# A change to a kernel

A Trainium2 kernel in Tile for eight cores. Each change is traced through the code before it is run; then its result is given, and at the end why.

## The inputs

From the reference program:

~~~python
D_MODEL = 1024
BATCH = 1
SEQ = 1024
DEPTH = 1
ATT_HEADS = 6
ATT_HEAD_DIM = 64
ATT_WIDTH = ATT_HEADS * ATT_HEAD_DIM
IDX_HEADS = 4
IDX_DIM = 64
TOPK_MAX = 256
QBLOCK = 32
POOL_GROUPS = 4
POOL_GROUP_DIM = 64
POOL_WIDTH = POOL_GROUPS * POOL_GROUP_DIM
POOL_WINDOWS = (2, 4, 8, 16)
GLA_HEADS = 4
GLA_DK = 48
GLA_DV = 96
GLA_KEY_WIDTH = GLA_HEADS * GLA_DK
GLA_VAL_WIDTH = GLA_HEADS * GLA_DV
GLA_GATE_RANK = 16
GLA_TAU = 16.0
GLA_CHUNK = 64
MIX_WIDTH = ATT_WIDTH + POOL_WIDTH + GLA_VAL_WIDTH
EPS = 1e-6
IN_SPLITS = (
    ATT_WIDTH, ATT_WIDTH, ATT_WIDTH, ATT_WIDTH,
    IDX_HEADS * IDX_DIM, IDX_DIM, IDX_HEADS,
    POOL_WIDTH, POOL_WIDTH,
    GLA_KEY_WIDTH, GLA_KEY_WIDTH, GLA_VAL_WIDTH,
    GLA_GATE_RANK, GLA_VAL_WIDTH,
)
IN_WIDTH = sum(IN_SPLITS)
kernel_name = "hybrid_dsa_pool_gla_parallel"
_drawn_inputs = setup_float32
def setup_float32(seed: int = 0) -> dict:
    key = jax.random.key(0)
    ks = jax.random.split(key, 12)
    f32 = jnp.float32
    x = jax.random.normal(ks[0], (BATCH, SEQ, D_MODEL), f32)
    norm_g = 1.0 + 0.05 * jax.random.normal(ks[1], (DEPTH, D_MODEL), f32)
    w_in = jax.random.normal(ks[2], (DEPTH, D_MODEL, IN_WIDTH), f32) * D_MODEL ** -0.5
    att_q_gain = 1.0 + 0.05 * jax.random.normal(ks[3], (DEPTH, ATT_HEAD_DIM), f32)
    att_k_gain = 1.0 + 0.05 * jax.random.normal(ks[4], (DEPTH, ATT_HEAD_DIM), f32)
    pool_w = jax.random.normal(ks[5], (DEPTH, POOL_GROUPS, POOL_GROUP_DIM, POOL_GROUP_DIM), f32) * POOL_GROUP_DIM ** -0.5
    pool_scale = 1.0 + 0.1 * jax.random.normal(ks[6], (DEPTH, POOL_WIDTH), f32)
    gla_w_gate = jax.random.normal(ks[7], (DEPTH, GLA_GATE_RANK, GLA_KEY_WIDTH), f32) * GLA_GATE_RANK ** -0.5
    gla_b_gate = 0.1 * jax.random.normal(ks[8], (DEPTH, GLA_KEY_WIDTH), f32)
    gla_out_gain = 1.0 + 0.05 * jax.random.normal(ks[9], (DEPTH, GLA_DV), f32)
    w_out = jax.random.normal(ks[10], (DEPTH, MIX_WIDTH, D_MODEL), f32) * MIX_WIDTH ** -0.5
    return {"x": x, "norm_g": norm_g, "w_in": w_in, "att_q_gain": att_q_gain,
            "att_k_gain": att_k_gain, "pool_w": pool_w, "pool_scale": pool_scale,
            "gla_w_gate": gla_w_gate, "gla_b_gate": gla_b_gate,
            "gla_out_gain": gla_out_gain, "w_out": w_out}
def setup_float32(seed=0):
    import zlib
    import numpy as np
    out = dict(_drawn_inputs(seed))
    spreads = {}
    factors = {'att_q_gain': 8.0,
     'att_k_gain': 8.0,
     'gla_b_gate': 3.658,
     'gla_out_gain': 3.138,
     'pool_scale': 3.318}
    for name, (base, spread) in spreads.items():
        noise = np.random.default_rng([zlib.crc32(name.encode()), seed]).standard_normal(out[name].shape)
        drawn = base * np.exp(spread * noise) if base else spread * noise
        out[name] = __import__('jax').numpy.asarray(drawn.astype(out[name].dtype))
    for name, factor in factors.items():
        out[name] = (out[name] * factor).astype(out[name].dtype)
    return out
def setup_inputs():
    return {k: jnp.asarray(v).astype(jnp.bfloat16) for k, v in setup_float32(0).items()}
~~~

## The kernel

This version passes the check below.

~~~python
import numpy as np
import concourse.bass as bass
import concourse.tile as tile
from concourse import mybir, masks
from concourse.kernels.custom_comms.operand import DstId, remote_transfer
from concourse.libnrt import (
    TRN2_NUM_CORES_PER_NODE,
    PhysicalAddress,
    get_dma_mask_from_physical,
    logical_to_physical_core_id,
)
DBG = ()
BF = mybir.dt.bfloat16
F32 = mybir.dt.float32
ALU = mybir.AluOpType
ACT = mybir.ActivationFunctionType
AX = mybir.AxisListType
GROUPS = [list(range(8))]
NEG = -1.0e30
NBIS = 11
EPS = 1e-6
WINDOWS = (2, 4, 8, 16)
def input_shard_spec():
    return {"x": (None, ("core_a", "core_b", "hbm"), None)}
def _tables():
    import ml_dtypes
    bf = ml_dtypes.bfloat16
    p = np.arange(128)
    small = np.zeros((8, 128, 91), np.float32)
    band = np.zeros((8, 128, 8, 128), np.float32)
    for c in range(8):
        t = c * 128 + p
        small[c, :, 0] = t
        small[c, :, 1] = np.where(t < 256, -1e29, 3e38)
        below = 1.001 / np.sqrt(np.maximum(t - 254.0, 1.0))
        width = below + 1.001 / 16
        small[c, :, 74] = width / 2 - below
        small[c, :, 75:91] = width[:, None] * 2.0 ** -(np.arange(16) + 1.0)
        for cp in range(8):
            small[c, :, 2 + cp] = 0.0 if cp < c else NEG
            for j in range(8):
                small[c, :, 10 + cp * 8 + j] = 1.0 if cp < j < c else 0.0
        for g, w in enumerate(WINDOWS):
            for tt in range(128):
                cnt = min(c * 128 + tt + 1, w)
                for s in range(tt - w + 1, tt + 1):
                    if s >= 0:
                        band[c, s, g, tt] += 1.0 / cnt
                    elif c > 0:
                        band[c, 128 + s, 4 + g, tt] += 1.0 / cnt
                band[c, tt, g, tt] -= 1.0
    s = p[:, None]
    t = p[None, :]
    mats = np.zeros((128, 4, 128), np.float32)
    mats[:, 0] = ((s <= t).astype(np.float32) - (s <= 63)) / 16
    mats[:, 1] = (s <= t) / 16.0
    mats[:, 2] = -mats[:, 0]
    mats[:, 3] = (s > t) / 16.0
    tri = (s <= t).astype(np.float32)
    return small, band.astype(bf), mats, tri.astype(bf)
def _routes(node_id_4):
    phys = [logical_to_physical_core_id(lg, node_id_4, trn_type="TRN2") for lg in range(TRN2_NUM_CORES_PER_NODE)]
    res = {}
    for lg, ps in enumerate(phys):
        root = phys[lg - lg % 8]
        res[ps] = (lg % 8, root, get_dma_mask_from_physical(ps, root) & 0xFFFF)
    return res
def kernel(tc, ins, outs):
    nc = tc.nc
    V, S, G, T = nc.vector, nc.scalar, nc.gpsimd, nc.tensor
    x_in = ins["x"][0]
    w_in = ins["w_in"][0]
    w_out = ins["w_out"][0]
    out = outs[0][0]
    small_np, band_np, mats_np, tri_np = _tables()
    small_d = nc.inline_tensor(small_np, name="smalltab")
    band_d = nc.inline_tensor(band_np, name="bandtab")
    mats_d = nc.inline_tensor(mats_np, name="matstab")
    tri_d = nc.inline_tensor(tri_np, name="tritab")
    E = mybir.EngineType
    with tc.sbuf_pool(name="sb", bufs=1) as sb, tc.psum_pool(name="ps", bufs=1) as ps, \
            tc.manual_schedule(engines={E.PE, E.Activation, E.DVE, E.SP}):
        def t_(shape, dt, name):
            return sb.tile(shape, dt, name=name)
        def big(dt=F32, shape=(128, 1024)):
            return ps.tile(list(shape), dt, name="bigp", tag="bigp", bufs=3)
        def sml(shape, dt=F32):
            return ps.tile(list(shape), dt, name="smlp", tag="smlp", bufs=2)
        def dbg(name, ap, dt=None):
            if name in DBG:
                d = nc.dram_tensor("dbg_" + name, list(ap.shape), dt or F32)
                nc.sync.dma_start(out=d[:], in_=ap)
        xrow = t_([128, 1024], BF, "xrow")
        nc.sync.dma_start(out=xrow[:], in_=x_in)
        gcol = t_([128, 8], BF, "gcol")
        nc.scalar.dma_start(out=gcol[:], in_=ins["norm_g"][0].rearrange("(k p) -> p k", p=128))
        def wtile(n, name):
            return sb.tile([128, 8, n], BF, name=name, tag=name)
        def wload(w, o, c0, n):
            nc.sync.dma_start(out=w[:, :, o:o + n], in_=w_in[:, c0:c0 + n].rearrange("(k p) c -> p k c", p=128))
        w_idx = wtile(324, "w_idx")
        wload(w_idx, 0, 1536, 324)
        w_gg = wtile(16, "w_gg")
        wload(w_gg, 0, 3140, 16)
        wg = t_([17, 192], BF, "wg")
        nc.sync.dma_start(out=wg[0:16, :], in_=ins["gla_w_gate"][0])
        nc.sync.dma_start(out=wg[16:17, :], in_=ins["gla_b_gate"][0].rearrange("(o c) -> o c", o=1))
        w_k = wtile(384, "w_k")
        wload(w_k, 0, 384, 384)
        pid = nc.gpsimd.partition_id()
        small = t_([128, 91], F32, "small")
        G.dma_start(out=small[:], in_=small_d[bass.ds(pid, 1), :, :].rearrange("a p f -> (a p) f"))
        band = t_([128, 8, 128], BF, "band")
        G.dma_start(out=band[:], in_=band_d[bass.ds(pid, 1), :, :, :].rearrange("a p g f -> (a p) g f"))
        qg = t_([128, 1], BF, "qg")
        kg = t_([128, 1], BF, "kg")
        for half in range(2):
            nc.sync.dma_start(out=qg[half * 64:half * 64 + 64, :], in_=ins["att_q_gain"][0].rearrange("(d o) -> d o", o=1))
            nc.sync.dma_start(out=kg[half * 64:half * 64 + 64, :], in_=ins["att_k_gain"][0].rearrange("(d o) -> d o", o=1))
        zeros = t_([128, 512], BF, "zeros")
        V.memset(zeros[:], 0.0)
        ones_f = t_([128, 1], F32, "ones_f")
        V.memset(ones_f[:], 1.0)
        warm = t_([128, 1], F32, "warm")
        S.activation(warm[:], ones_f[:], ACT.Exp)
        ident = t_([128, 128], BF, "ident")
        with tc.high_priority():
            masks.make_identity(nc, ident[:])
        iota = sb.tile([128, 1024], F32, name="iota", tag="iota")
        G.iota(iota[:], pattern=[[1, 1024]], base=0, channel_multiplier=0, allow_small_or_imprecise_dtypes=True)
        neg8 = t_([128, 8], F32, "neg8")
        V.memset(neg8[:], -1e38)
        iota8 = t_([128, 8], F32, "iota8")
        G.tensor_copy(iota8[:], iota[:, 0:8])
        half = t_([128, 1], F32, "half")
        V.memset(half[:], 0.5)
        mhalf = t_([128, 8], F32, "mhalf")
        V.memset(mhalf[:], -0.5)
        pw = t_([128, 2, 128], BF, "pw")
        V.memset(pw[:], 0.0)
        kv = t_([128, 774], BF, "kv")
        vview = kv[:, 384:774].rearrange("p (h d) -> p h d", h=6)
        V.memset(vview[:, :, 64:65], 1.0)
        qT = t_([128, 3, 2, 128], BF, "qT")
        V.memset(qT[:], 0.0)
        ggr = t_([128, 32], BF, "ggr")
        V.memset(ggr[:], 1.0)
        glog = t_([128, 4, 64], F32, "glog")
        G.memset(glog[:], 0.0)
        qk_t = t_([128, 4, 4, 64], BF, "qk_t")
        G.memset(qk_t[:], 0.0)
        ktT = t_([128, 4, 128], BF, "ktT")
        G.memset(ktT[:], 0.0)
        A = t_([128, 4, 128], BF, "A")
        G.memset(A[:], 0.0)
        sin_b = t_([128, 2, 2, 96], BF, "sin_b")
        G.memset(sin_b[:], 0.0)
        gst = t_([128, 326], F32, "gst")
        G.memset(gst[:, 194:198], 0.0)
        gcf = t_([128, 8], F32, "gcf")
        V.tensor_copy(gcf[:], gcol[:])
        def warm_pe(n, o=None):
            o = big() if o is None else o
            for _ in range(n):
                T.matmul(o[:, 0:512], zeros[:, 0:128], zeros[:], start=True, stop=True)
        warm_pe(5)
        junk = sb.tile([128, 1024], BF, name="junk", tag="junk")
        ssq = t_([128, 1], F32, "ssq")
        rstd = t_([128, 1], F32, "rstd")
        hr = t_([128, 1], F32, "hr")
        rsc = t_([128, 1], F32, "rsc")
        r64 = t_([128, 1], F32, "r64")
        xh = t_([128, 8, 128], BF, "xh")
        xl = t_([128, 8, 128], BF, "xl")
        tps = []
        for q in range(2):
            tp = sml([128, 4, 128], BF)
            tps.append(tp)
            for kk in range(4):
                k = q * 4 + kk
                T.transpose(tp[:, kk, :], xrow[:, k * 128:(k + 1) * 128], ident[:])
        warm_pe(5)
        xg = sb.tile([128, 8, 128], F32, name="xg", tag="su")
        for q in range(2):
            ks = slice(q * 4, q * 4 + 4)
            V.tensor_tensor(xg[:, ks, :], tps[q][:], gcf[:, ks].unsqueeze(2).to_broadcast([128, 4, 128]), ALU.mult)
            S.copy(xh[:, ks, :], xg[:, ks, :])
        for q in range(2):
            ks = slice(q * 4, q * 4 + 4)
            V.tensor_sub(xl[:, ks, :], xg[:, ks, :], xh[:, ks, :])
        S.activation(junk[:], xrow[:], ACT.Square, accum_out=ssq[:])
        with tc.high_priority():
            G.tensor_scalar(ssq[:], ssq[:], 1.0 / 1024, EPS, ALU.mult, ALU.add)
            G.tensor_tensor(rstd[:], ssq[:], mhalf[:, 0:1], ALU.pow)
        V.tensor_scalar(hr[:], rstd[:], 0.5, None, ALU.mult)
        V.tensor_scalar(rsc[:], rstd[:], 48 ** -0.5, None, ALU.mult)
        V.scalar_tensor_tensor(r64[:], rstd[:], 1.0 / 64, rstd[:], ALU.mult, ALU.mult)
        def pj(o, w, c0, n, xs, first, last):
            for k in range(8):
                T.matmul(o, xs[:, k, :], w[:, k, c0:c0 + n], start=(first and k == 0), stop=(last and k == 7))
        def proj(o, w, c0, n):
            pj(o, w, c0, n, xh, True, True)
        def gather(dst, src, pat, stream=None):
            with tc.collective(replica_groups=GROUPS, shared_outs=[dst], sems=1, stream=stream) as cc:
                (recv,) = cc.sems
                inc = cc.remote_dma_broadcast_einops(dst, src, remote_sem=recv, repeat=pat)
                cc.wait_inc(recv, inc, acquire=[dst])
        pik = big(shape=(128, 68))
        piq_ = big()
        pj(pik[:], w_idx, 256, 68, xh, True, False)
        pj(piq_[:, 0:256], w_idx, 0, 256, xh, True, False)
        pj(pik[:], w_idx, 256, 68, xl, False, True)
        ikf = t_([128, 64], F32, "ikf")
        V.tensor_scalar(ikf[:], pik[:, 0:64], rstd[:], None, ALU.mult)
        ikr = t_([128, 128], BF, "ikr")
        V.tensor_copy(ikr[:, 0:64], ikf[:])
        V.tensor_sub(ikr[:, 64:128], ikf[:], ikr[:, 0:64])
        iw = t_([128, 4], F32, "iw")
        pj(piq_[:, 0:256], w_idx, 0, 256, xl, False, True)
        pgg = sml([128, 16])
        proj(pgg[:], w_gg, 0, 16)
        S.activation(ggr[:, 0:16], pgg[:], ACT.Copy, scale=rstd[:])
        tpg = sml([32, 128], BF)
        T.transpose(tpg[:], ggr[:], ident[:])
        tpk = sml([128, 128], BF)
        T.transpose(tpk[:], ikr[:], ident[:])
        ggT = t_([32, 128], BF, "ggT")
        S.copy(ggT[:], tpg[:])
        pgz = sml([128, 192])
        T.matmul(pgz[:], ggT[0:17, :], wg[:], start=True, stop=True)
        gab = t_([128, 192], F32, "gab")
        gmn = t_([128, 192], F32, "gmn")
        ikT = t_([128, 128], BF, "ikT")
        V.tensor_copy(ikT[:], tpk[:])
        S.copy(iw[:], pik[:, 64:68])
        ikall = t_([128, 8, 128], BF, "ikall")
        with tc.high_priority():
            gather(ikall[:], ikT[:], "R p f -> S p R f")
        w_v = wtile(384, "w_v")
        V.tensor_copy(w_v[0:1, 0, 0:1], ikT[0:1, 0:1])
        wload(w_v, 0, 768, 384)
        w_gla = wtile(768, "w_gla")
        wload(w_gla, 0, 2372, 768)
        w_q = wtile(384, "w_q")
        wload(w_q, 0, 0, 384)
        w_puz = wtile(512, "w_puz")
        wload(w_puz, 0, 1860, 512)
        mats = t_([128, 4, 128], F32, "mats")
        nc.sync.dma_start(out=mats[:], in_=mats_d[:])
        triones = t_([128, 1024], BF, "triones")
        G.memset(triones[:, 128:1024], 1.0)
        tri = triones[:, 0:128]
        nc.sync.dma_start(out=tri, in_=tri_d[:])
        w_z = wtile(768, "w_z")
        wload(w_z, 0, 1152, 384)
        wload(w_z, 384, 3156, 384)
        for e in range(2):
            nc.sync.dma_start(out=pw[e * 64:e * 64 + 64, :, e * 64:e * 64 + 64],
                              in_=ins["pool_w"][0].rearrange("(j e) c d -> e c j d", e=2)[e])
        mixs = t_([128, 2], BF, "mixs")
        nc.sync.dma_start(out=mixs[:], in_=ins["pool_scale"][0].rearrange("(k p) -> p k", p=128))
        ogain = t_([128, 96], BF, "ogain")
        nc.sync.dma_start(out=ogain[:], in_=ins["gla_out_gain"][0].partition_broadcast(128))
        iqr = t_([128, 4, 2, 2, 64], BF, "iqr")
        piq = piq_[:, 0:256].rearrange("p (h d) -> p h d", h=4)
        for dup in range(2):
            S.copy(iqr[:, :, 0, dup, :], piq)
        for dup in range(2):
            V.tensor_sub(iqr[:, :, 1, dup, :], piq, iqr[:, :, 0, dup, :])
        S.activation(gab[:], pgz[:], ACT.Abs)
        S.copy(gmn[:], pgz[:])
        G.tensor_scalar(gmn[:], gmn[:], 0.0, None, ALU.min)
        S.activation(gab[:], gab[:], ACT.Exp, scale=-1.0)
        S.activation(gab[:], gab[:], ACT.Ln, bias=1.0)
        G.tensor_tensor(glog[:, :, 0:48], gmn[:].rearrange("p (h d) -> p h d", h=4), gab[:].rearrange("p (h d) -> p h d", h=4), ALU.subtract)
        iqT = t_([128, 8, 128], BF, "iqT")
        pkv = big()
        for k in range(4):
            T.matmul(pkv[:, 0:384], xh[:, k, :], w_k[:, k, :], start=(k == 0), stop=False)
        for q in range(2):
            tpq = sml([128, 4, 128], BF)
            for i in range(4):
                T.transpose(tpq[:, i, :], iqr[:, 2 * q + i // 2, i % 2, :, :].rearrange("p a d -> p (a d)"), ident[:])
            V.tensor_copy(iqT[:, q * 4:q * 4 + 4, :], tpq[:])
        for k in range(4, 8):
            T.matmul(pkv[:, 0:384], xh[:, k, :], w_k[:, k, :], start=False, stop=(k == 7))
        ksq = t_([128, 6, 64], F32, "ksq")
        S.activation(ksq[:].rearrange("p h d -> p (h d)"), pkv[:, 0:384], ACT.Square)
        cneg = sb.tile([128, 1024], F32, name="cneg", tag="cneg")
        V.tensor_scalar(cneg[:], iota[:], small[:, 0:1], NEG, ALU.is_gt, ALU.mult)
        qkg = t_([128, 1], F32, "qkg")
        V.scalar_tensor_tensor(qkg[:], qg[:], 0.125, kg[:], ALU.mult, ALU.mult)
        km = t_([128, 6], F32, "km")
        V.reduce_sum(km[:], ksq[:], axis=AX.X)
        V.tensor_scalar(km[:], km[:], r64[:], EPS, ALU.mult, ALU.add)
        with tc.high_priority():
            G.tensor_tensor(km[:], km[:], mhalf[:, 0:6], ALU.pow)
        kr = t_([128, 6, 64], BF, "kr")
        score = t_([128, 1024], F32, "score")
        ikflat = ikall[:].rearrange("p r f -> p (r f)")
        sps = {}
        def s_mm(h):
            sps[h] = sp = big()
            for c in range(2):
                for l in range(2):
                    T.matmul(sp[:, c * 512:(c + 1) * 512], iqT[:, 2 * h + l, :], ikflat[:, c * 512:(c + 1) * 512], start=(l == 0), stop=(l == 1))
        rls = {}
        def s_relu(h):
            rls[h] = sb.tile([128, 1024], F32, name="rl", tag="rl", bufs=3)
            S.activation(rls[h][:], sps[h][:], ACT.Relu)
        su = sb.tile([128, 1024], F32, name="su", tag="su")
        def s_acc(h):
            if h == 0:
                V.tensor_scalar(su[:], rls[h][:], iw[:, 0:1], None, ALU.mult)
            else:
                V.scalar_tensor_tensor(su[:], rls[h][:], iw[:, h:h + 1], su[:], ALU.mult, ALU.add)
        s_mm(0)
        s_mm(1)
        s_relu(0)
        s_relu(1)
        s_acc(0)
        s_mm(2)
        s_relu(2)
        s_acc(1)
        s_mm(3)
        s_relu(3)
        s_acc(2)
        for k in range(8):
            T.matmul(pkv[:, 512:896], xh[:, k, :], w_v[:, k, :], start=(k == 0), stop=(k == 7))
        S.activation(warm[:], ones_f[:], ACT.Exp)
        s_acc(3)
        ssc = t_([128, 1], F32, "ssc")
        S.activation(junk[:], su[:], ACT.Square, accum_out=ssc[:])
        sroot = t_([128, 1], F32, "sroot")
        with tc.high_priority():
            G.tensor_tensor(sroot[:], ssc[:], half[:], ALU.pow)
        V.tensor_add(score[:], su[:], cneg[:])
        V.tensor_scalar(km[:], km[:], rstd[:], None, ALU.mult)
        V.tensor_tensor(kr[:], pkv[:, 0:384].rearrange("p (h d) -> p h d", h=6), km[:].unsqueeze(2).to_broadcast([128, 6, 64]), ALU.mult)
        F = {}
        def p_k():
            F["tpk3"] = tpk3 = sml([128, 3, 128], BF)
            for j in range(3):
                T.transpose(tpk3[:, j, :], kr[:, 2 * j:2 * j + 2, :].rearrange("p h d -> p (h d)"), ident[:])
        def f_v():
            S.activation(vview[:, :, 0:64], pkv[:, 512:896].rearrange("p (h d) -> p h d", h=6), ACT.Copy, scale=rstd[:])
            S.copy(kv[:, 0:384].rearrange("p (j f) -> p j f", j=3), F["tpk3"][:])
            with tc.high_priority():
                gather(KV[:], kv[:], "R p f -> S p R f")
        KV = t_([128, 8, 774], BF, "KV")
        zz = sb.tile([128, 1024], BF, name="zz", tag="bh", bufs=2)
        sgn = t_([128, 1], F32, "sgn")
        G.tensor_scalar(zz[:], score[:], 0.0, None, ALU.is_equal)
        KT = KV[:, :, 0:384]
        VA = KV[:, :, 384:774]
        dbg("score", score[:])
        gqk = t_([128, 2, 192], F32, "gqk")
        gv = t_([128, 4, 96], BF, "gv")
        def p_g():
            F["pg"] = pg = big()
            proj(pg[:, 512:896], w_gla, 0, 384)
            proj(pg[:, 0:384], w_gla, 384, 384)
        def f_gq():
            S.activation(gqk[:, 0, :], F["pg"][:, 512:704], ACT.Copy, scale=rsc[:])
            S.activation(gqk[:, 1, :], F["pg"][:, 704:896], ACT.Copy, scale=rstd[:])
        def f_sign():
            S.activation(junk[:], score[:], ACT.Sign, accum_out=sgn[:])
            with tc.high_priority():
                G.tensor_scalar(qb[:], sgn[:], 2.0 ** -101, 256.0 * 2.0 ** -100, ALU.mult, ALU.add)
        def f_gv():
            S.activation(gv[:].rearrange("p h d -> p (h d)"), F["pg"][:, 0:384], ACT.Copy, scale=rstd[:])
        eb = t_([128, 4, 192], F32, "eb")
        def p_mats():
            F["pb"] = pb = big()
            for m in range(4):
                o0 = (m // 2) * 512 + (m % 2) * 192
                T.matmul(pb[:, o0:o0 + 192], mats[:, m, :], glog[:, :, 0:48], start=True, stop=True)
        def f_eb():
            S.activation(eb[:].rearrange("p (b m) f -> p b (m f)", b=2), F["pb"][:].rearrange("p (b f) -> p b f", b=2)[:, :, 0:384], ACT.Exp)
            with tc.high_priority():
                for m in (3, 2, 0, 1):
                    G.tensor_tensor(qk_t[:, m, :, 0:48], gqk[:, m // 2, :].rearrange("p (h d) -> p h d", h=4), eb[:, m, :].rearrange("p (h d) -> p h d", h=4), ALU.mult)
        def p_state():
            F["pS"] = pS = sml([128, 196])
            for h in range(4):
                j, e = h // 2, h % 2
                T.matmul(pS[e * 64:e * 64 + 64, j * 96:j * 96 + 96], qk_t[:, 3, h, :], gv[:, h, :], start=True, stop=True)
            for j in range(2):
                T.matmul(pS[:, 192 + j:193 + j], glog[:, 2 * j:2 * j + 2, :], ones_f[:], start=True, stop=True)
        def f_state():
            pS = F["pS"]
            S.copy(gst[:, 0:192], pS[:, 0:192])
            S.activation(gst[:, 192:194], pS[:, 192:194], ACT.Copy, scale=1.0 / 16)
        GS = t_([128, 8, 326], F32, "GS")
        def f_gsgather():
            with tc.high_priority():
                gather(GS[:], gst[:], "R p f -> S p R f")
        qkT = t_([128, 2, 2, 128], BF, "qkT")
        def p_qkt():
            F["tpt"] = tpt = sml([128, 6, 128], BF)
            for i in range(3):
                for j in range(2):
                    T.transpose(tpt[:, (4, 0, 2)[i] + j, :], qk_t[:, (2, 0, 1)[i], 2 * j:2 * j + 2, :].rearrange("p h d -> p (h d)"), ident[:])
        def f_qkt():
            tpt = F["tpt"]
            ktv = ktT[:].rearrange("p (j e) f -> p j e f", e=2)
            for e in range(2):
                S.copy(ktv[e * 64:e * 64 + 64, :, e, :], tpt[e * 64:e * 64 + 64, 4:6, :])
        def f_qkt2():
            S.copy(qkT[:].rearrange("p i j f -> p (i j) f"), F["tpt"][:, 0:4, :])
        def p_A():
            F["pA"] = pA = sml([128, 4, 128])
            for h in range(4):
                j, e = h // 2, h % 2
                T.matmul(pA[0:64, h, :], ktT[:, h, 0:64], qkT[:, 0, j, :], start=True, stop=True)
                T.matmul(pA[64:128, h, 64:128], ktT[:, h, 64:128], qkT[:, 0, j, 64:128], start=True, stop=True)
        def f_A():
            pA = F["pA"]
            V.tensor_tensor(A[0:64, :, :], pA[0:64, :, :], tri[0:64, :].unsqueeze(1).to_broadcast([64, 4, 128]), ALU.mult)
            V.tensor_tensor(A[64:128, :, 64:128], pA[64:128, :, 64:128], tri[64:128, 64:128].unsqueeze(1).to_broadcast([64, 4, 64]), ALU.mult)
        qs = t_([128, 384], F32, "qs")
        qsq = t_([128, 6, 64], F32, "qsq")
        qm = t_([128, 6], F32, "qm")
        qr = t_([128, 6, 64], BF, "qr")
        def p_q():
            F["pqu"] = pqu = big()
            proj(pqu[:, 0:384], w_q, 0, 384)
        def p_pu():
            proj(F["pqu"][:, 512:768], w_puz, 0, 256)
        def f_q():
            S.copy(qs[:], F["pqu"][:, 0:384])
            with tc.high_priority():
                G.tensor_tensor(qsq[:].rearrange("p h d -> p (h d)"), qs[:], qs[:], ALU.mult)
        def f_q2():
            V.reduce_sum(qm[:], qsq[:], axis=AX.X)
            with tc.high_priority():
                G.tensor_scalar(qm[:], qm[:], r64[:], EPS, ALU.mult, ALU.add)
                G.tensor_tensor(qm[:], qm[:], mhalf[:, 0:6], ALU.pow)
                G.tensor_scalar(qm[:], qm[:], rstd[:], None, ALU.mult)
                G.tensor_tensor(qr[:], qs[:].rearrange("p (h d) -> p h d", h=6), qm[:].unsqueeze(2).to_broadcast([128, 6, 64]), ALU.mult)
        def p_qT():
            F["tpq3"] = tpq3 = sml([128, 3, 128], BF)
            for j in range(3):
                T.transpose(tpq3[:, j, :], qr[:, 2 * j:2 * j + 2, :].rearrange("p h d -> p (h d)"), ident[:])
        def f_qT():
            tpq3 = F["tpq3"]
            for e in range(2):
                S.activation(qT[e * 64:e * 64 + 64, :, e, :], tpq3[e * 64:e * 64 + 64, :, :], ACT.Copy, scale=qkg[e * 64:e * 64 + 64, :])
        pu = gst[:, 198:326].bitcast(BF)
        def f_pu():
            S.activation(pu, F["pqu"][:, 512:768], ACT.Copy, scale=rstd[:])
        th = sb.tile([128, 1024], F32, name="th", tag="cneg")
        gate = t_([128, 1024], BF, "gate")
        def p_pz():
            F["pgt"] = pgt = big()
            proj(pgt[:, 384:512], w_puz, 256, 128)
            proj(pgt[:, 512:640], w_puz, 384, 128)
        def p_az():
            proj(F["pgt"][:, 0:384], w_z, 0, 384)
        def p_gz():
            proj(F["pgt"][:, 640:1024], w_z, 384, 384)
        zc = sb.tile([128, 1024], F32, name="zc", tag="iota")
        gzo = t_([128, 4, 96], BF, "gzo")
        azg = t_([128, 384], BF, "azg")
        def f_tanh():
            S.activation(th[:], F["pgt"][:], ACT.Tanh, scale=hr[:])
            S.copy(zc[:], F["pgt"][:])
            G.tensor_tensor(th[:, 384:640], th[:, 384:640], zc[:, 384:640], ALU.mult)
            G.tensor_tensor(gate[:, 384:640], th[:, 384:640], zc[:, 384:640], ALU.add)
        def v_az():
            V.scalar_tensor_tensor(azg[:], th[:, 0:384], 1.0, zc[:, 0:384], ALU.add, ALU.mult)
        def v_gz():
            V.scalar_tensor_tensor(gate[:, 640:1024], th[:, 640:1024], 1.0, zc[:, 640:1024], ALU.add, ALU.mult)
            G.tensor_tensor(gzo[:], gate[:, 640:1024].rearrange("p (h d) -> p h d", h=4), ogain[:].unsqueeze(1).to_broadcast([128, 4, 96]), ALU.mult)
        pre = sb.tile([128, 1024], F32, name="pre", tag="rl", bufs=3)
        zT = sb.tile([128, 8, 128], BF, name="zT", tag="pT", bufs=2)
        qb = t_([128, 1], F32, "qb")
        quota = t_([128, 1], F32, "quota")
        score2 = sb.tile([128, 1024], F32, name="score2", tag="su")
        def p_zero():
            F["tpz"] = tpz = sml([128, 8, 128], BF)
            for r in range(8):
                T.transpose(tpz[:, r, :], zz[:, r * 128:(r + 1) * 128], ident[:])
        def f_zero():
            S.copy(zT[:], F["tpz"][:])
        def p_cnt():
            F["cnt"] = cnt = big()
            for r in range(8):
                for c0, c1 in ((r * 128, 512), (max(512, r * 128), 1024)):
                    if c0 < c1:
                        T.matmul(cnt[:, c0:c1], zT[:, r, :], triones[:, c0 - r * 128:c1 - r * 128], start=(r == 0), stop=(r == (3 if c1 == 512 else 7)))
        def f_zero2():
            S.activation(quota[:], F["cnt"][:, 1023:1024], ACT.Identity, scale=-(2.0 ** -101), bias=qb[:])
            S.activation(pre[:], F["cnt"][:], ACT.Relu, scale=2.0 ** -100, bias=quota[:])
            with tc.high_priority():
                G.tensor_tensor(score2[:], score[:], pre[:], ALU.subtract)
        y = t_([128, 1024], BF, "y")
        yT = t_([128, 8, 128], BF, "yT")
        hsel = t_([128, 256], BF, "hsel")
        mixf = t_([128, 2], F32, "mixf")
        plT = t_([128, 2, 128], BF, "plT")
        GSv = GS[:, :, 0:192].rearrange("p r (j f) -> p r j f", j=2)
        wx = t_([128, 2, 8, 8], F32, "wx")
        wl = t_([128, 2, 8], F32, "wl")
        gsc = t_([128, 7, 2, 96], F32, "gsc")
        om = t_([128, 4], F32, "om")
        og = t_([128, 4, 96], BF, "og")
        osq = t_([128, 4, 96], BF, "osq")
        ysc = t_([128, 256], F32, "ysc")
        osc = t_([128, 4, 96], F32, "osc")
        prev = (pid + 7) % 8
        def g_halo():
            G.tensor_copy(hsel[96:128, :], GS[96:128, bass.ds(prev, 1), 198:326].bitcast(BF).rearrange("p a f -> p (a f)"))
        def g_wl():
            for j in range(2):
                G.tensor_tensor(wx[:, j], small[:, 10:74].rearrange("p (a b) -> p b a", a=8),
                                GS[:, :, 192 + j:193 + j].to_broadcast([128, 8, 8]), ALU.mult)
            for n in (4, 2, 1):
                G.tensor_tensor(wx[:, :, 0:n], wx[:, :, 0:n], wx[:, :, n:2 * n], ALU.add)
            G.tensor_tensor(wl[:], wx[:, :, 0], small[:, 2:10].unsqueeze(1).to_broadcast([128, 2, 8]), ALU.add)
        def g_carry():
            S.activation(wl[:], wl[:], ACT.Exp)
            for j in range(2):
                G.tensor_tensor(gsc[:, :, j, :], GSv[:, 0:7, j, :], wl[:, j, 0:7].unsqueeze(2).to_broadcast([128, 7, 96]), ALU.mult)
            G.tensor_tensor(gsc[:, 0:3], gsc[:, 0:3], gsc[:, 3:6], ALU.add)
            G.tensor_tensor(gsc[:, 0], gsc[:, 0], gsc[:, 6], ALU.add)
            G.tensor_tensor(gsc[:, 1], gsc[:, 1], gsc[:, 2], ALU.add)
            for e in range(2):
                G.tensor_tensor(sin_b[e * 64:e * 64 + 64, :, e, :], gsc[e * 64:e * 64 + 64, 0], gsc[e * 64:e * 64 + 64, 1], ALU.add)
        def g_pool():
            pp = sml([128, 2, 128])
            for j in range(2):
                for e in range(2):
                    g = 2 * j + e
                    o_ = pp[e * 64:e * 64 + 64, j, :]
                    T.matmul(o_, pu[:, g * 64:g * 64 + 64], band[:, g, :], start=True, stop=False)
                    T.matmul(o_, hsel[96:128, g * 64:g * 64 + 64], band[96:128, 4 + g, :], start=False, stop=True)
            S.copy(plT[:], pp[:])
        def g_pool2():
            pyb = sml([128, 256])
            for j in range(2):
                T.matmul(pyb[:, j * 128:(j + 1) * 128], plT[:, j, :], pw[:, j, :], start=True, stop=True)
            S.activation(ysc[:, 0:256], pyb[:], ACT.Copy, scale=hr[:])
            G.tensor_tensor(y[:, 384:640], ysc[:, 0:256], gate[:, 384:640], ALU.mult)
        def g_O():
            F["pO"] = pO = sml([128, 4, 96])
            for h in range(4):
                j, e = h // 2, h % 2
                T.matmul(pO[:, h, :], A[:, h, :], gv[:, h, :], start=True, stop=False)
                T.matmul(pO[:, h, :], qkT[:, 1, j, :], sin_b[:, j, e, :], start=False, stop=True)
            for h in range(4):
                S.activation(osq[:, h, :], pO[:, h, :], ACT.Square, accum_out=om[:, h:h + 1])
            S.copy(osc[:], pO[:])
            G.tensor_tensor(og[:], osc[:], gzo[:], ALU.mult)
            G.tensor_scalar(om[:], om[:], 1.0 / 96, EPS, ALU.mult, ALU.add)
            G.tensor_tensor(om[:], om[:], mhalf[:, 0:4], ALU.pow)
            G.tensor_scalar(om[:], om[:], hr[:], None, ALU.mult)
            G.tensor_tensor(y[:, 640:1024].rearrange("p (h d) -> p h d", h=4), og[:], om[:].unsqueeze(2).to_broadcast([128, 4, 96]), ALU.mult)
        fill = [[p_k, f_v, p_q], [f_sign, p_zero], [f_gq, p_mats], [f_gv, f_q, p_pu], [f_zero, p_cnt, p_pz], [f_eb, f_q2, p_state, p_az],
                [f_pu, p_gz], [f_zero2, f_state, f_gsgather, p_qkt], [f_qkt, p_qT], [f_qkt2, p_A], []]
        p_g()
        cj = sb.tile([128, 1024], BF, name="cj", tag="bh", bufs=2)
        cja = t_([128, 512], BF, "cja")
        steps = t_([128, 16], F32, "steps")
        tbs = t_([128, NBIS + 2], F32, "tbs")
        V.tensor_scalar(tbs[:, 0:1], small[:, 74:75], sroot[:], None, ALU.mult)
        V.tensor_scalar(steps[:], small[:, 75:91], sroot[:], None, ALU.mult)
        c1s = t_([128, NBIS], F32, "c1s")
        a2s = t_([128, NBIS], F32, "a2s")
        ind = t_([128, NBIS], F32, "ind")
        tms = t_([128, NBIS], F32, "tms")
        wo = t_([128, 8, 1024], BF, "wo")
        for i in range(NBIS):
            tb = tbs[:, i:i + 1]
            S.activation(cja[:], score[:, 512:1024], ACT.Sign, scale=-1.0, bias=tb, accum_out=a2s[:, i:i + 1])
            V.tensor_scalar(cj[:, 0:512], score[:, 0:512], tb, None, ALU.is_ge, ALU.add, accum_out=c1s[:, i:i + 1])
            V.tensor_sub(tms[:, i:i + 1], tb, steps[:, i + 1:i + 2])
            V.scalar_tensor_tensor(ind[:, i:i + 1], c1s[:, i:i + 1], 2.0, a2s[:, i:i + 1], ALU.mult, ALU.is_ge)
            V.scalar_tensor_tensor(tbs[:, i + 1:i + 2], ind[:, i:i + 1], steps[:, i:i + 1], tms[:, i:i + 1], ALU.mult, ALU.add)
            for f in fill[i]:
                f()
            if i == 9:
                V.tensor_copy(wo[0:1, 0, 0:1], steps[0:1, 0:1])
                for q in range(2):
                    nc.sync.dma_start(out=wo[:, q * 4:q * 4 + 4, :], in_=w_out[q * 512:q * 512 + 512, :].rearrange("(m p) n -> p m n", p=128))
        tbe = tbs[:, NBIS + 1:NBIS + 2]
        V.scalar_tensor_tensor(tbe, steps[:, NBIS:NBIS + 1], 1.25, tbs[:, NBIS:NBIS + 1], ALU.mult, ALU.add)
        tail = t_([128, 3], F32, "tail")
        f_qT()
        S.activation(junk[:], score2[:], ACT.Sign, scale=-1.0, bias=tbe, accum_out=tail[:, 0:1])
        f_tanh()
        g_halo()
        g_wl()
        warm_pe(8)
        below = sb.tile([128, 1024], F32, name="below", tag="rl", bufs=3)
        V.tensor_scalar(below[:], score2[:], tbe, -3.0e30, ALU.is_ge, ALU.mult)
        V.tensor_add(below[:], below[:], score2[:])
        V.tensor_scalar(tail[:, 1:2], tail[:, 0:1], 0.5, -257.5, ALU.mult, ALU.add)
        mx8 = t_([128, 8], F32, "mx8")
        V.max(mx8[:], below[:])
        V.tensor_scalar(tail[:, 1:2], tail[:, 1:2], -0.5, 6.5, ALU.max, ALU.min)
        sel8 = t_([128, 8], F32, "sel8")
        thr = t_([128, 1], F32, "thr")
        V.scalar_tensor_tensor(sel8[:], iota8[:], tail[:, 1:2], neg8[:], ALU.is_lt, ALU.mult)
        V.tensor_tensor_reduce(out=sel8[:], in0=sel8[:], in1=mx8[:], scale=1.0, scalar=-3.0e38, op0=ALU.add, op1=ALU.max, accum_out=thr[:])
        V.tensor_scalar(thr[:], thr[:], small[:, 1:2], -1e29, ALU.min, ALU.max)
        mb = t_([128, 1024], BF, "mb")
        V.tensor_scalar(mb[:], score2[:], thr[:], NEG, ALU.is_lt, ALU.mult)
        dbg("sel", mb[:], BF)
        mxh = t_([128, 6], F32, "mxh")
        nmx = t_([128, 6], F32, "nmx")
        rs = t_([128, 6], F32, "rs")
        sjs, tps, pTs, srows, pos = {}, {}, {}, {}, {}
        def a_srow(h):
            j, e = h // 2, h % 2
            srows[h] = srow = big()
            for c in range(2):
                T.matmul(srow[:, c * 512:(c + 1) * 512], qT[:, j, e, :], KT[:, c * 4:(c + 1) * 4, j * 128:(j + 1) * 128], start=True, stop=True)
        def a_max(h):
            sjs[h] = sj = sb.tile([128, 1024], F32, name="sj", tag="rl", bufs=3)
            V.tensor_tensor_reduce(out=sj[:], in0=srows[h][:], in1=mb[:], scale=1.0, scalar=-3.0e38, op0=ALU.add, op1=ALU.max, accum_out=mxh[:, h:h + 1])
            V.tensor_scalar(nmx[:, h:h + 1], mxh[:, h:h + 1], -1.0, None, ALU.mult)
        def a_exp(h):
            p = sb.tile([128, 1024], BF, name="p", tag="bh", bufs=2)
            S.activation(p[:], sjs[h][:], ACT.Exp, bias=nmx[:, h:h + 1])
            tps[h] = tp = big(BF, (128, 8, 128))
            for r in range(8):
                T.transpose(tp[:, r, :], p[:, r * 128:(r + 1) * 128], ident[:])
        def a_ev(h):
            pTs[h] = pT = sb.tile([128, 8, 128], BF, name="pT", tag="pT", bufs=2)
            V.tensor_copy(pT[:, 0:4, :], tps[h][:, 0:4, :])
            S.copy(pT[:, 4:8, :], tps[h][:, 4:8, :])
        def a_pv(h):
            if h % 2 == 0:
                pos[h // 2] = sml([128, 2, 65])
            for r in range(8):
                T.matmul(pos[h // 2][:, h % 2, :], pTs[h][:, r, :], VA[:, r, h * 65:(h + 1) * 65], start=(r == 0), stop=(r == 7))
        def a_y(j):
            po = pos[j]
            V.reciprocal(rs[:, 2 * j:2 * j + 2], po[:, :, 64])
            V.tensor_scalar(rs[:, 2 * j:2 * j + 2], rs[:, 2 * j:2 * j + 2], hr[:], None, ALU.mult)
            for e in range(2):
                h = 2 * j + e
                V.scalar_tensor_tensor(y[:, h * 64:(h + 1) * 64], po[:, e, 0:64], rs[:, h:h + 1], azg[:, h * 64:(h + 1) * 64], ALU.mult, ALU.mult)
        pout = None
        def o_mm(m, last=False):
            for c in range(2):
                T.matmul(pout[c][:], yT[:, m, :], wo[:, m, c * 512:(c + 1) * 512], start=False, stop=last)
        a_srow(0)
        a_srow(1)
        a_max(0)
        a_max(1)
        a_exp(0)
        v_az()
        a_srow(2)
        a_exp(1)
        g_carry()
        a_ev(0)
        a_max(2)
        a_pv(0)
        a_srow(3)
        a_exp(2)
        a_ev(1)
        v_gz()
        a_max(3)
        a_pv(1)
        a_y(0)
        f_A()
        a_srow(4)
        a_exp(3)
        a_ev(2)
        a_max(4)
        a_pv(2)
        g_pool()
        g_pool2()
        a_srow(5)
        a_exp(4)
        a_ev(3)
        a_max(5)
        a_pv(3)
        a_y(1)
        g_O()
        V.tensor_copy(mixf[:], mixs[:])
        a_exp(5)
        a_ev(4)
        a_pv(4)
        tpy = big(BF, (128, 2, 128))
        for j in range(2):
            T.transpose(tpy[:, j, :], y[:, j * 128:(j + 1) * 128], ident[:])
        S.copy(yT[:, 0:2, :], tpy[:])
        a_ev(5)
        a_pv(5)
        a_y(2)
        pout = [big(shape=(128, 512)), sml([128, 512])]
        for c in range(2):
            T.matmul(pout[c][:], ident[:], xrow[:, c * 512:(c + 1) * 512], start=True, stop=False)
        o_mm(0)
        o_mm(1)
        tpy = big(BF, (128, 6, 128))
        for m in range(3, 8):
            T.transpose(tpy[:, m - 2, :], y[:, m * 128:(m + 1) * 128], ident[:])
        T.transpose(tpy[:, 0, :], y[:, 256:384], ident[:])
        for m in (3, 4):
            S.activation(yT[:, m, :], tpy[:, m - 2, :], ACT.Copy, scale=mixf[:, m - 3:m - 2])
        V.tensor_copy(yT[:, 5:8, :], tpy[:, 3:6, :])
        S.copy(yT[:, 2, :], tpy[:, 0, :])
        for m in (3, 4, 5, 6, 7):
            o_mm(m)
        o_mm(2, True)
        dbg("y", y[:], BF)
        fin = t_([128, 1024], BF, "fin")
        S.copy(fin[:, 0:512], pout[0][:])
        V.tensor_copy(fin[:, 512:1024], pout[1][:])
        every = sb.tile([128, 8, 1024], BF, name="every", tag="w_gla")
        outv = out.rearrange("(r p) f -> p r f", p=128)
        alike = _routes(0) == _routes(1)
        with tc.collective(replica_groups=GROUPS, shared_outs=[every[:]], sems=4) as cc:
            for arm in tc.SwitchCoreId([E.Pool, E.SP, E.Activation], n=TRN2_NUM_CORES_PER_NODE * (1 if alike else 4)):
                routes = _routes(arm.node_id_4 & 1)
                rank, root, mask = routes[arm.pa.phys]
                if rank:
                    pa = PhysicalAddress.from_phys(root)
                    for piece in range(4):
                        cs = slice(piece * 256, piece * 256 + 256)
                        cc.remote_dma_fused([remote_transfer(
                            dst_ids=[DstId(rid=pa.rid, pnc=pa.pnc)], dma_engine_mask=mask,
                            remote_sem=cc.sems[piece].sem, src=fin[:, cs], dst=every[:, rank, cs])])
                else:
                    cc.wait_entry_barrier(synchronizes=[every[:]])
                    total = sum(bin(m).count("1") for r, ro, m in routes.values() if ro == root and r)
                    nc.gpsimd.dma_start(out=outv[:, 0, :], in_=fin[:])
                    for piece in range(4):
                        cs = slice(piece * 256, piece * 256 + 256)
                        cc.wait_inc(cc.sems[piece], total, acquire=[every[:, :, cs]])
                        (nc.sync, nc.scalar)[piece % 2].dma_start(out=outv[:, 1:8, cs], in_=every[:, 1:8, cs])
~~~

## The check

Each version is built for the chip and then run in the instruction-level simulator with its race detector on. The run must end, and the outputs must be finite and agree with the reference within bounds. A version can fail by a data race, a semaphore race, a deadlock, NaN or inf, wrong values, a read of memory that it has not written, or a refusal by the build. The simulator fills memory that was never written with NaN and refuses most reads of bytes that still belong to an earlier tile. Tile gives a tile its slot at its first write; tiles of one tag take their slots in the order in which the code first writes them, while other ready work may be reordered; a deadlock over slots is found when the kernel is built.

## Change 1, to the kernel above

~~~diff
--- before.py
+++ after.py
@@ -243,14 +243,14 @@
         wload(w_gla, 0, 2372, 768)
         w_q = wtile(384, "w_q")
         wload(w_q, 0, 0, 384)
-        w_puz = wtile(512, "w_puz")
-        wload(w_puz, 0, 1860, 512)
         mats = t_([128, 4, 128], F32, "mats")
         nc.sync.dma_start(out=mats[:], in_=mats_d[:])
         triones = t_([128, 1024], BF, "triones")
         G.memset(triones[:, 128:1024], 1.0)
         tri = triones[:, 0:128]
         nc.sync.dma_start(out=tri, in_=tri_d[:])
+        w_puz = wtile(512, "w_puz")
+        wload(w_puz, 0, 1860, 512)
         w_z = wtile(768, "w_z")
         wload(w_z, 0, 1152, 384)
         wload(w_z, 384, 3156, 384)
@@ -344,6 +344,7 @@
                 T.transpose(tpk3[:, j, :], kr[:, 2 * j:2 * j + 2, :].rearrange("p h d -> p (h d)"), ident[:])
         def f_v():
             S.activation(vview[:, :, 0:64], pkv[:, 512:896].rearrange("p (h d) -> p h d", h=6), ACT.Copy, scale=rstd[:])
+        def f_k():
             S.copy(kv[:, 0:384].rearrange("p (j f) -> p j f", j=3), F["tpk3"][:])
             with tc.high_priority():
                 gather(KV[:], kv[:], "R p f -> S p R f")
@@ -358,6 +359,7 @@
         gv = t_([128, 4, 96], BF, "gv")
         def p_g():
             F["pg"] = pg = big()
+            warm_pe(4, pg)
             proj(pg[:, 512:896], w_gla, 0, 384)
             proj(pg[:, 0:384], w_gla, 384, 384)
         def f_gq():
@@ -414,10 +416,12 @@
                 j, e = h // 2, h % 2
                 T.matmul(pA[0:64, h, :], ktT[:, h, 0:64], qkT[:, 0, j, :], start=True, stop=True)
                 T.matmul(pA[64:128, h, 64:128], ktT[:, h, 64:128], qkT[:, 0, j, 64:128], start=True, stop=True)
+        As = sb.tile([128, 4, 128], BF, name="As", tag="junk")
         def f_A():
-            pA = F["pA"]
-            V.tensor_tensor(A[0:64, :, :], pA[0:64, :, :], tri[0:64, :].unsqueeze(1).to_broadcast([64, 4, 128]), ALU.mult)
-            V.tensor_tensor(A[64:128, :, 64:128], pA[64:128, :, 64:128], tri[64:128, 64:128].unsqueeze(1).to_broadcast([64, 4, 64]), ALU.mult)
+            S.copy(As[0:64, :, :], F["pA"][0:64, :, :])
+            S.copy(As[64:128, :, 64:128], F["pA"][64:128, :, 64:128])
+            G.tensor_tensor(A[0:64, :, :], As[0:64, :, :], tri[0:64, :].unsqueeze(1).to_broadcast([64, 4, 128]), ALU.mult)
+            G.tensor_tensor(A[64:128, :, 64:128], As[64:128, :, 64:128], tri[64:128, 64:128].unsqueeze(1).to_broadcast([64, 4, 64]), ALU.mult)
         qs = t_([128, 384], F32, "qs")
         qsq = t_([128, 6, 64], F32, "qsq")
         qm = t_([128, 6], F32, "qm")
@@ -465,6 +469,7 @@
         def f_tanh():
             S.activation(th[:], F["pgt"][:], ACT.Tanh, scale=hr[:])
             S.copy(zc[:], F["pgt"][:])
+        def g_pz():
             G.tensor_tensor(th[:, 384:640], th[:, 384:640], zc[:, 384:640], ALU.mult)
             G.tensor_tensor(gate[:, 384:640], th[:, 384:640], zc[:, 384:640], ALU.add)
         def v_az():
@@ -556,8 +561,9 @@
             G.tensor_tensor(om[:], om[:], mhalf[:, 0:4], ALU.pow)
             G.tensor_scalar(om[:], om[:], hr[:], None, ALU.mult)
             G.tensor_tensor(y[:, 640:1024].rearrange("p (h d) -> p h d", h=4), og[:], om[:].unsqueeze(2).to_broadcast([128, 4, 96]), ALU.mult)
-        fill = [[p_k, f_v, p_q], [f_sign, p_zero], [f_gq, p_mats], [f_gv, f_q, p_pu], [f_zero, p_cnt, p_pz], [f_eb, f_q2, p_state, p_az],
-                [f_pu, p_gz], [f_zero2, f_state, f_gsgather, p_qkt], [f_qkt, p_qT], [f_qkt2, p_A], []]
+        fill = [[p_k, f_v, p_q], [f_k, f_q, p_zero, p_mats], [f_zero, p_pu], [f_gq, f_q2], [f_gv, p_cnt], [f_eb, p_state],
+                [f_zero2], [f_state, f_pu, f_gsgather, p_qkt], [f_qkt, p_qT], [f_qkt2, p_A, p_pz], [p_az, p_gz]]
+        f_sign()
         p_g()
         cj = sb.tile([128, 1024], BF, name="cj", tag="bh", bufs=2)
         cja = t_([128, 512], BF, "cja")
@@ -588,9 +594,12 @@
         tail = t_([128, 3], F32, "tail")
         f_qT()
         S.activation(junk[:], score2[:], ACT.Sign, scale=-1.0, bias=tbe, accum_out=tail[:, 0:1])
-        f_tanh()
         g_halo()
         g_wl()
+        f_tanh()
+        g_pool()
+        g_carry()
+        f_A()
         warm_pe(8)
         below = sb.tile([128, 1024], F32, name="below", tag="rl", bufs=3)
         V.tensor_scalar(below[:], score2[:], tbe, -3.0e30, ALU.is_ge, ALU.mult)
@@ -610,7 +619,7 @@
         mxh = t_([128, 6], F32, "mxh")
         nmx = t_([128, 6], F32, "nmx")
         rs = t_([128, 6], F32, "rs")
-        sjs, tps, pTs, srows, pos = {}, {}, {}, {}, {}
+        sjs, tps, pTs, srows, pos, ps_ = {}, {}, {}, {}, {}, {}
         def a_srow(h):
             j, e = h // 2, h % 2
             srows[h] = srow = big()
@@ -621,8 +630,10 @@
             V.tensor_tensor_reduce(out=sj[:], in0=srows[h][:], in1=mb[:], scale=1.0, scalar=-3.0e38, op0=ALU.add, op1=ALU.max, accum_out=mxh[:, h:h + 1])
             V.tensor_scalar(nmx[:, h:h + 1], mxh[:, h:h + 1], -1.0, None, ALU.mult)
         def a_exp(h):
-            p = sb.tile([128, 1024], BF, name="p", tag="bh", bufs=2)
+            ps_[h] = p = sb.tile([128, 1024], BF, name="p", tag="bh", bufs=2)
             S.activation(p[:], sjs[h][:], ACT.Exp, bias=nmx[:, h:h + 1])
+        def a_tp(h):
+            p = ps_[h]
             tps[h] = tp = big(BF, (128, 8, 128))
             for r in range(8):
                 T.transpose(tp[:, r, :], p[:, r * 128:(r + 1) * 128], ident[:])
@@ -648,42 +659,31 @@
                 T.matmul(pout[c][:], yT[:, m, :], wo[:, m, c * 512:(c + 1) * 512], start=False, stop=last)
         a_srow(0)
         a_srow(1)
+        g_pool2()
+        warm_pe(8)
         a_max(0)
+        a_srow(2)
         a_max(1)
-        a_exp(0)
         v_az()
-        a_srow(2)
-        a_exp(1)
-        g_carry()
-        a_ev(0)
-        a_max(2)
-        a_pv(0)
-        a_srow(3)
-        a_exp(2)
-        a_ev(1)
-        v_gz()
-        a_max(3)
-        a_pv(1)
-        a_y(0)
-        f_A()
-        a_srow(4)
-        a_exp(3)
-        a_ev(2)
-        a_max(4)
-        a_pv(2)
-        g_pool()
-        g_pool2()
-        a_srow(5)
-        a_exp(4)
-        a_ev(3)
-        a_max(5)
-        a_pv(3)
-        a_y(1)
-        g_O()
-        V.tensor_copy(mixf[:], mixs[:])
-        a_exp(5)
-        a_ev(4)
-        a_pv(4)
+        for h in range(6):
+            a_exp(h)
+            a_tp(h)
+            if h < 4:
+                a_max(h + 2)
+            if h:
+                a_ev(h - 1)
+            if h < 3:
+                a_srow(h + 3)
+            if h:
+                a_pv(h - 1)
+            if h == 2:
+                a_y(0)
+                v_gz()
+                g_pz()
+            if h == 4:
+                a_y(1)
+                g_O()
+                V.tensor_copy(mixf[:], mixs[:])
         tpy = big(BF, (128, 2, 128))
         for j in range(2):
             T.transpose(tpy[:, j, :], y[:, j * 128:(j + 1) * 128], ident[:])
~~~

### Trace

1. The hunks, in diff order.
   - The `w_puz` load moves behind the loads of `mats` and `tri` on the SP queue.
   - `f_v` splits into `f_v` (v part of `kv`) and `f_k` (k part of `kv`, then the KV gather).
   - `p_g` gains `warm_pe(4, pg)`, which writes `pg[:, 0:512]`, one PSUM bank.
   - `As`, a bf16 [128,4,128] tile of tag `junk`, appears. `f_A` becomes two ACT copies out of PSUM and two Pool multiplies.
   - `f_tanh` splits: its two Pool lines, on `th` and `gate` columns 384:640, become `g_pz`.
   - `fill` is reordered, and `f_sign` is issued before `p_g`.
   - After the loop come `g_halo`, `g_wl`, `f_tanh`, `g_pool`, `g_carry`, `f_A`.
   - `a_exp` splits into `a_exp` and `a_tp`, joined by dict `ps_`.
   - The head sequence becomes a loop over h, with `g_pool2` and a `warm_pe(8)` ahead of it. Tags touched are `bigp`, `smlp`, `rl`, `bh`, `pT`.

2. The `w_puz` load: is its first reader ahead of it? Readers are `p_pu` at i=2 and `p_pz` at i=9, both traced long after the `wload`. `mats` and `tri` also keep their writers ahead of `p_mats` and `f_A`. This closes.

3. The `f_v` / `f_k` split: does the gather leave before both halves of `kv` exist? `f_v` is in `fill[0]` and writes `vview[:, :, 0:64]`. `f_k` is in `fill[1]`; it reads `F["tpk3"]`, written by `p_k` in `fill[0]`, and then calls `gather(KV[:], kv[:], ...)`. The ones column was memset earlier. All 774 columns are written first, so it closes.

4. `warm_pe(4, pg)`: do these matmuls spoil the projection? They write bank columns 0:512 with start and stop set. Then `proj(pg[:, 0:384], ...)` restarts with k==0. The Trainium skill's PSUM page says a `first_mm` matmul clears the bits of the bank and overwrites, and that matmuls complete in program order. Columns 512:896 lie in the other bank. No residue reaches `gv`.

5. The new `f_A`: the operands are legal, since ACT reads PSUM while Pool reads only `As` and `tri` in SBUF. Does it read an unwritten corner? The copies fill `As[0:64, :, :]` and `As[64:128, :, 64:128]`, and the Pool lines read exactly those. `A[64:128, :, 0:64]` keeps its zero memset. Slot of tag `junk`: the last use of the old tile is the Sign activation into `junk[:]` after the loop, and `As` is first written later, in `f_A`. This closes.

6. The bisection's `bigp` slots, three of them. Before the loop `pkv` and `pg` are live.
   - i=0: `f_v` ends `pkv`, and `p_q` opens `pqu`, for which the drained score slot serves.
   - i=1: `p_mats` opens `pb` in `pkv`'s slot.
   - i=4: `f_gv` ends `pg` just before `p_cnt` opens `cnt`.
   - i=5: `f_eb` ends `pb`. i=6: `f_zero2` ends `cnt`. i=7: `f_pu` ends `pqu`.
   - i=9: `p_pz` opens `pgt`, completed by `p_az` and `p_gz` at i=10 and read by `f_tanh`.
   
   At most three are live. Each release precedes the request in the traced order, so no cycle appears.

7. The `smlp` slots, two. `tpk3` is drained by `f_k`, `tpz` (i=1) by `f_zero` (i=2), `pS` (i=5) by `f_state` (i=7). `tpt` (i=7) and `tpq3` (i=8) are live together. `f_qkt2` (i=9) ends `tpt` before `p_A` opens `pA`. After the loop `f_qT` ends `tpq3`, so `pp` can open in `g_pool`; `f_A` ends `pA` before `pyb`. This closes.

8. Producer order in `fill`: `f_q` (i=1) precedes `f_q2` (i=3). `f_gq` (i=3) and `p_mats` (i=1) precede `f_eb` (i=5), which precedes `p_state`. `f_state` and `f_pu` both precede `f_gsgather` at i=7. `f_sign` writes `qb` before `f_zero2`, and `qb` is created above the call. All closes.

9. The head loop. Before it `srow0`, `srow1`, the warm tile and `srow2` pass through the three slots; `a_max(0)` comes before `a_srow(2)`.
   - h=0: `a_tp(0)` opens `tp0`, `a_max(2)` drains `srow2`, `a_srow(3)` follows.
   - h=2: `a_tp(2)`, `a_max(4)`, `a_ev(1)`, `a_srow(5)`, `a_pv(1)`, then `a_y(0)`, which needs `pos[0]` from heads 0 and 1 and `azg` from `v_az`; both exist.
   - h=5: `a_ev(4)`, `a_pv(4)`, with head 5 finished behind the loop.
   
   `rl` holds `sj(h)`, `sj(h+1)` and `sj(h+2)` at most, three slots, and `a_exp(h)` stands before `a_max(h+2)`. `p` of head h needs the slot of head h-2, whose transposes are already issued. No slot cycle.

10. The moved pool branch. `g_pool` reads `pu`, `hsel` and `band`; `g_halo` writes `hsel` just before. Good. `g_pool2` runs after `a_srow(1)`, before the head loop. Its last line is `G.tensor_tensor(y[:, 384:640], ysc[:, 0:256], gate[:, 384:640], ALU.mult)`. Who has written `gate[:, 384:640]` by then?
    - Earlier, `f_tanh` did, with `G.tensor_tensor(gate[:, 384:640], th[:, 384:640], zc[:, 384:640], ALU.add)`.
    - Now that line is in `g_pz`. The only call of `g_pz()` is under `if h == 2:` in the loop.
    - The other writer, `v_gz`, covers columns 640:1024 only, and is also at h == 2.
    - There is no memset of `gate`; it is a tile of its own tag by `t_`.
    
    So the multiply reads 256 columns of bf16 in all 128 partitions that no earlier instruction writes, and the tile has had no write at all.

11. Can Tile's freedom on Pool rescue this? Pool is not in the `manual_schedule` set, so ready work may be reordered. But dependencies follow the access history in program order: the read in `g_pool2` comes first, so the later write in `g_pz` is ordered after it. No edge makes the read wait for `g_pz`, and overtaking would break the write-after-read edge. The read before first write holds on every schedule.

12. Remaining places. `g_carry` after `g_wl` keeps `wl` ordered, and `g_O` at h == 4 finds `sin_b`, `A` and `gzo` written. `mixf` is written before its readers. Nothing else suspect.

13. Weighing. One fault is certain: `g_pool2` consumes `gate[:, 384:640]` before `g_pz` produces it. Since `gate` gets its slot only at a first write, the reader touches a tile without one, or NaN-filled bytes. The natural report is a read of memory never written; less likely the same ordering shows up as a build-time deadlock over the slot, or as NaN in `y`. The forecast is a failure by an unwritten read.

Verdict before the run: it reads memory that it has not written, or goes out of bounds (chance of passing: 3 in 100).

### Result

The version read memory that it had not written, or went out of bounds.

~~~text
concourse.bass_interp.WorkerFailure: Worker process crashed during simulation: 1 (exit code 1), 2 (exit code 1), 3 (exit code 1), 4 (exit code 1), 5 (exit code 1), 6 (exit code 1), 7 (exit code 1), 8 (exit code 1)
Worker 1 raised RuntimeError: Attempt to read data for sbuf tensor gate_414 (id: 91) accessed memory that's uninitialized
(The other workers' errors are in this exception's `raised`, and on stderr.)
~~~

## Trying a fix

Step 10 found it: the message's `gate_414`, reported by Worker 1, is the `gate` tile, whose columns 384:640 `g_pool2` reads ahead of `g_pz`. A repair must put the write first; calling `g_pz()` just before `g_pool2()` keeps both the split and the early pool branch.

~~~diff
--- before.py
+++ after.py
@@ -660,4 +660,5 @@
         a_srow(0)
         a_srow(1)
+        g_pz()
         g_pool2()
         warm_pe(8)
@@ -680,5 +681,4 @@
                 a_y(0)
                 v_gz()
-                g_pz()
             if h == 4:
                 a_y(1)
~~~

`f_tanh` has written `th` and `zc` by then, so `g_pz` fills `gate[:, 384:640]` before `g_pool2` multiplies by it. `v_az` and `v_gz` use other columns, and no tile or PSUM slot is added. The remaining risk is a fault in the rest of the reordering that the early crash hid, such as a race; a recount of `bigp`, `smlp`, `rl`, `bh` and `pT` found no slot cycle. Chance of passing: 88 in 100.

The patched version passed the check.

The pass confirms that writing `gate[:, 384:640]` ahead of `g_pool2` cures the fault, and the race that the forecast feared did not show; the patched version was not run on a chip. It gives up the late place of `g_pz` at h == 2, part of the change. The code shows another place: the multiply alone could follow `g_pz` there. No hunk was tested alone.

## Why change 1 failed

The rule is that a read of a tile by ACT, DVE or Pool must come after a write of the same bytes in the traced order: Tile draws its own edges from that order, so they do not hold a read back for a write that is traced later. It comes from the code's order and the simulator's refusal of the read. Before the change `f_tanh` held the write and was called ahead of `g_pool2`.

On a chip (not run) the multiply would take whatever bytes lay in SBUF, so `y[:, 384:640]`, and through `yT` the output, would be wrong: real harm.

The trace in hindsight. Step 10 decided it, and it holds.

Step 13's alternatives, a build-time slot deadlock or NaN in `y`, are settled: the build finished and the simulator refused the read. Step 11 rested on how Tile orders ready Pool work; the result agrees with it. The slot closures in steps 6, 7 and 9 agree with a build that finished. The values computed after the read were out of reach of the first run; the patched version ran to the end and passed, which agrees with steps 8 and 12.

To carry over. When a function is split and its halves are called at different places, list every column range the moved half writes and find each reader's call site; a reader called before the moved writer reads unwritten bytes, or old values where an earlier write covered the same bytes.
